# A change to a kernel

A Trainium2 kernel in raw Bass. Each change is traced through the code before it is run; then its result is given, and at the end why.

## The inputs

From the reference program:

~~~python
D_MODEL = 1024
BATCH = 1
SEQ = 128
DEPTH = 2
DEC_BATCH = 1
DEC_SEQ = 256
PAST_LEN = 128
GRID_W = 64
N_MIXERS = 2
N_LAYERS_A = (DEPTH + 1) // 2
N_LAYERS_B = DEPTH // 2
CONV_W = 5
CHUNK = 64
E_A = 2 * D_MODEL
H_A = 4
DH_A = E_A // H_A
QKV_BLOCK = 4
E_B = 2 * D_MODEL
P_B = 64
H_B = E_B // P_B
G_B = 4
HG_B = H_B // G_B
D_STATE = 128
MOE_GROUPS = 4
MOE_EXPERTS = 4
TOP_K_E = 2
D_FF_E = 256
ALPHA = (2.0 * DEPTH) ** 0.25
BETA = (8.0 * DEPTH) ** -0.25
EPS = 1e-5
kernel_name = 'hybrid_mlstm_ssd_hmoe_diffusion_step'
~~~

The reference program's inputs, by name, type and shape:

~~~text
x_prompt: float32 [1, 128, 1024]
x_sample: float32 [1, 256, 1024]
state_mlstm_C: float32 [1, 1, 2, 4, 512, 512]
state_mlstm_n: float32 [1, 1, 2, 4, 512]
state_mlstm_m: float32 [1, 1, 2, 4]
state_ssd: float32 [1, 1, 2, 32, 64, 128]
c: float32 [1, 1024]
c_ctx: float32 [1024]
ada_w: float32 [2, 1024, 6144]
ada_b: float32 [2, 6144]
ln_w: float32 [2, 2, 1024]
ln_b: float32 [2, 2, 1024]
a_w_in: float32 [1, 1024, 4096]
a_conv_w: float32 [1, 5, 2048]
a_conv_b: float32 [1, 2048]
a_w_q: float32 [1, 512, 4, 4]
a_w_k: float32 [1, 512, 4, 4]
a_w_v: float32 [1, 512, 4, 4]
a_w_gates: float32 [1, 6144, 16]
a_b_gates: float32 [1, 16]
a_norm_w: float32 [1, 2048]
a_skip: float32 [1, 2048]
a_w_down: float32 [1, 2048, 1024]
b_w_in: float32 [1, 1024, 5184]
b_conv_w: float32 [1, 5, 3072]
b_conv_b: float32 [1, 3072]
b_dt_bias: float32 [1, 2, 32]
b_a_log: float32 [1, 2, 32]
b_d_skip: float32 [1, 32]
b_norm_w: float32 [1, 2048]
b_w_out: float32 [1, 2048, 1024]
moe_w_rg: float32 [2, 1024, 4]
moe_b_rg: float32 [2, 4]
moe_w_re: float32 [2, 4, 1024, 4]
moe_b_re: float32 [2, 4, 4]
moe_w_gate: float32 [2, 4, 4, 1024, 256]
moe_w_up: float32 [2, 4, 4, 1024, 256]
moe_w_down: float32 [2, 4, 4, 256, 1024]
~~~

## The kernel

This version passes the check below. Parts that the changes do not touch are left out, as marked.

~~~python
from contextlib import ExitStack
import concourse.bass as bass
from concourse import mybir
F32 = mybir.dt.float32
BF16 = mybir.dt.bfloat16
F16 = mybir.dt.float16
U32 = mybir.dt.uint32
ALU = mybir.AluOpType
ACT = mybir.ActivationFunctionType
X = mybir.AxisListType.X
P = 128
TP, TS = 128, 256
# ... lines 13 to 15 left out
D = 1024
# ... lines 17 to 19 left out
DEPTH = 2
# ... lines 21 to 44 left out
FREE = NEXP - FIXED
# ... lines 46 to 53 left out
MSLABS = 42
# ... lines 55 to 59 left out
def program(nc, i_, o_):
    ctx = ExitStack()
    with ctx:
# ... lines 63 to 65 left out
        def sem(name):
            if name not in sems:
                sems[name] = ctx.enter_context(nc.semaphore(name))
            return sems[name]
# ... lines 70 to 81 left out
        mod = sb("mod", DEPTH * 48 * 2)[:, :].rearrange("p (l j v) -> p l j v", l=DEPTH, v=2)
# ... lines 83 to 101 left out
        before = ctx.enter_context(nc.sbuf_tensor("before", [P, P], BF16))
# ... lines 103 to 127 left out
        bst = sm[:, 264:270]
        h_mv = v3(sm[:, 270:294], NT * H)
        h_rs = sm[:, 294:306]
        acs_end = sm[0:64, 306:307]
        arena = sb("arena", ARENA)
        at = [0]
        def region(cols, start=None):
            if start is not None:
                at[0] = start
            a = at[0]
            at[0] += cols
            assert at[0] <= ARENA, at[0]
            return arena[:, a:a + cols], a
        a_xc, _ = region(KE * T, 0)
        a_xc = v3(a_xc, KE)
        xu_r, xu_at = region(KE * W_PAD)
        a_xu = v3(xu_r, KE)
        q_r, _ = region(KE * T)
        a_qT = v3(q_r, KE)
        a_sz = v3(q_r, KE)
        k_r, _ = region(KE * T)
        a_kT = v3(k_r, KE)
        v_r, _ = region(NT * E2)
        a_v = v3(v_r, NT)
        scan_at = at[0]
        e_r, _ = region(2 * 2 * 5 * P)
        a_E = v4(e_r, 2, 2)
        a_pT, _ = region(5 * P)
        a_tmp = v3(region(2 * 512)[0], 2)
        a_kw = v3(region(2 * 512)[0], 2)
        a_cst = v3(region(2 * 512)[0], 2)
        a_cbuf = v3(region(2 * (W_PAD - 2 * PAD), scan_at)[0], 2)
        a_vb = v3(region(2 * T)[0], 2)
        a_bd = region(2 * 3 * P)[0].rearrange("p (s q b c) -> p s q b c", s=2, q=3, c=4)
        a_wq = region(3 * KE * 4)[0].rearrange("p (q k c) -> p q k c", q=3, k=KE)
        blockmask, _ = region(P)
        c_staged = [a_cst[:, i, :] for i in range(2)] + [
            x_tok[:, i // 2, 512 * (i % 2):512 * (i % 2) + 512] for i in range(CST - 2)]
        ada_early = v3(a_cst[:, 0, :], 2)
        ada_rows = lambda s: ada_early[:, s % 2, :]
        hT_free = hT.rearrange("p k t -> p (k t)")
        free = lambda o, n=D: arena[:, o:o + n]
        q_at = KE * T + KE * W_PAD
        gone_at, far_at = KE * T + 4 * D, ARENA - 7 * D
        later = KE * T + 2 * G * T + NT * E2
        e_at = later + NT * E2 + 2 * E2 + ZT * T + 3 * 2 * T + 2 * NT * P + T + 9 * 64
        c_rows = [v3(a, 2) for a in (free(q_at, 2 * D), x_tok.rearrange("p t c -> p (t c)")[:, 0:2 * D], free(far_at + 5 * D, 2 * D), free(e_at, 2 * D), hT_free[:, 0:2 * D])]
        c_products = (free(q_at + 2 * D), x_tok[:, 2, :], free(far_at + 4 * D), free(e_at + 3 * D), free(KE * T + 2 * D))
# ... lines 176 to 182 stand in the diff
        def column_landed(i):
            moe = (32, 32, 32, 16 * (NPAIR // 2))[i % 4] if i >= sum(COLUMNS[0:3]) else 0
            return sem(COLUMN_SEMS[i % 4]), 16 * (i // 4 + 1) + moe
        def column_slot(i):
            place = column_of[i][0]
            own = c_slots[place]
            return own[(i - sum(COLUMNS[0:place])) % len(own)]
        def columns_in(l, j):
            return 16 * len(range(j, sum(COLUMNS[0:3 + 2 * l]), 4))
        def rows_landed(l, t):
            return sem(f"pool_in{t}"), 32 * (l + 1) + columns_in(l, t)
        nrow = e_r[0:32, 0:P]
        a_h = v3(region(NT * E2, xu_at)[0], NT)
        a_rowG = v3(region(4 * T, xu_at)[0][0:H, :], 4)
        a_u = v3(region(2 * T)[0][0:H, :], 2)
        a_lf = v3(region(2 * T)[0][0:H, :], 2)
        a_b = v3(region(2 * T)[0][0:H, :], 2)
        a_nM = v3(region(2 * T)[0][0:H, :], 2)
        a_wi = v3(region(2 * T)[0][0:H, :], 2)
        a_fl = v3(region(2 * T)[0][0:H, :], 2)
        a_a = v3(gates_w[0:H, 0:2 * T], 2)
        a_grow = a_cbuf[0:96, 0, 0:T]
        ACROSS = ((1, 2), (2, 1))
        b_xs = v3(region(KE * T, 0)[0], KE)
        b_bc = v3(region(2 * G * T)[0], 2 * G)
        bx_r, _ = region(NT * E2)
        b_x = v3(bx_r, NT)
        _, y_at = region(NT * E2)
        b_h0 = v3(region(2 * E2)[0], 2)
        z_r, z_at = region(ZT * T)
        b_z = v3(z_r, ZT)
        b_row = region(3 * 2 * T)[0].rearrange("p (s u t) -> p s u t", s=3, u=2)
        xdt_0, _ = region(2 * NT * P)
        b_acs = region(T)[0][0:64, :]
        b_col = region(9 * 64)[0]
        b_E = v4(region(4 * 512)[0], 2, 2)
        b_cb = v4(region(2 * 2 * 512)[0], 2, 2)
        b_inter = region(2 * 2 * 512, y_at + 2 * P * KD)[0].rearrange("p (g t c) -> p g t c", g=2, t=2)
        b_sq = v3(gates_w[:, 0:2 * T], 2)
        b_pre = v3(region(4 * W_PAD, z_at)[0], 4)
        b_cbuf = v3(region(3 * (W_PAD - 2 * PAD))[0], 3)
        assert at[0] <= z_at + ZT * T
        b_dt, b_u, b_l, b_eq, b_es = (v3(region(5 * T, y_at)[0], 5)[0:64, i, :] for i in range(5))
        b_Bt = v3(region(G * P, y_at + 4096)[0], G)
        b_part = region(512)[0]
        xdt_1, _ = region(2 * NT * P)
        assert at[0] <= y_at + NT * E2
        b_xdt = [v4(x, 2, NT) for x in (xdt_0, xdt_1)]
# ... lines 231 to 253 left out
        m_pos, m_p1, m_ge, m_sl = (v3(region(NT * 16)[0], NT) for _ in range(4))
        m_cnt, m_n, m_end, m_base = (region(16)[0] for _ in range(4))
        m_e64 = region(16)[0]
        m_a64, m_more, m_cap = (region(16)[0] for _ in range(3))
        m_key, m_rank, m_top, m_first = (region(FREE)[0] for _ in range(4))
# ... lines 259 to 261 left out
        tmp_r, _ = region(NT * FREE * FREE)
# ... lines 263 to 270 left out
        r_mx, r_mp, r_m1, r_m2, r_gs, r_w1, r_w2, r_e2 = (region(NT)[0] for _ in range(8))
        r_eg, r_ohg, r_t4, r_sel, r_oh1, r_oh2 = (v3(region(NT * 4)[0], NT) for _ in range(6))
# ... lines 273 to 329 left out
        for s in range(8):
# ... lines 331 to 334 left out
            elif 4 <= s < 7:
# ... lines 336 to 373 left out
        def places_of(q):
            return sorted({p for p, _, _ in UNITS[q]})
# ... lines 376 to 418 left out
        for l in range(DEPTH):
# ... lines 420 to 424 left out
            for i in range(OVER):
                j = loop_sem[i]
                w_landed[l, MSLABS + i] = (f"ow_in{j}_{l}", loop_in[j])
# ... lines 428 to 432 left out
        filled = sem("filled")
# ... lines 434 to 458 left out
        def finish(ins, key=None):
# ... lines 460 to 463 left out
        def spend(ins, l, m, key=None):
# ... lines 465 to 487 left out
        def _(pe):
# ... lines 489 to 498 left out
            def ada_turn(s):
                if s == 0:
                    mod_key[0] = claim(pe, "mod", bank=5, freed_at=(sem("mod_ready"), 1))[0]
# ... lines 502 to 518 left out
            def project(stage, kind, ready):
                keys = [claim(pe, stage) for _ in range(2)]
# ... lines 521 to 531 left out
            def project_back(stage, kind, src, ready, at):
                ring_banks[0], next_bank[0] = 6, 0
                held = {}
                def part(half, kp, t):
# ... lines 536 to 547 left out
                    elif t == NT - 1:
# ... lines 549 to 551 left out
                for half in (0, 1):
                    keys = [claim(pe, stage) for _ in range(NT)]
# ... lines 554 to 579 left out
            def moe(l):
                L = f"_{l}"
# ... lines 582 to 648 left out
                def done_with(q, i):
                    p = UNITS[q][i][0]
                    return last_use(q, p) and all(p != later for later, _, _ in UNITS[q][i + 1:])
# ... lines 652 to 716 left out
                with pe.Fori(0, rounds) as p:
                    pe.wait_ge(*occupant[g])
                    for half in (0, 1):
                        pe.wait_ge(sem(f"ow_in{half}" + L), p * loop_in[half] + loop_in[half])
                        for j in range(4):
                            k = 4 * half + j
                            for u, place in enumerate(LOOPED):
                                n = slab_of["gu", place, half]
# ... lines 725 to 742 left out
                    for h, b in ((0, d0), (1, d1)):
                        pe.wait_ge(*occupant[b])
                        for f in (0, 1):
                            for u, place in enumerate(LOOPED):
                                n = slab_of["dn", place, 0]
# ... lines 748 to 772 left out
            pe.wait_ge(sem("csil_ready"), 1)
# ... lines 774 to 855 left out
            for h in range(H):
# ... lines 857 to 860 left out
                for d in range(2):
                    keys = [claim(pe, f"qc{d}") for _ in range(2)]
# ... lines 863 to 926 left out
            def norm_steps(n, rows_at, more):
                def at(stage, i):
                    if (stage, i) == (0, rows_at):
                        gate_rows(n)
                    elif (stage, i) == (2, 7):
                        turn_norm(n, 0, (0, 1))
                    elif (stage, i) == (2, 9):
# ... lines 934 to 952 left out
            def columns():
                pe.wait_ge(sem("brows_ready"), 1)
                key, ps = claim(pe, "bcol")
                for t in range(NT):
                    nc.tensor.transpose(ps[:, 64 * t:64 * t + 64], b_acs[:, P * t:P * t + P], ident[0:64, 0:64])
                    last = nc.tensor.transpose(ps[:, 192 + 64 * t:256 + 64 * t], b_dt[:, P * t:P * t + P],
                                               ident[0:64, 0:64])
                finish(last, key)
                key, ps = claim(pe, "bcol")
                for t in range(NT):
                    last = nc.tensor.transpose(ps[:, 64 * t:64 * t + 64], b_es[:, P * t:P * t + P], ident[0:64, 0:64])
                finish(last, key)
# ... lines 965 to 992 left out
            for i in range(12):
# ... lines 994 to 996 left out
                elif i == 3:
                    columns()
                elif i == 5:
# ... lines 1000 to 1002 left out
                elif i == 6:
# ... lines 1004 to 1043 left out
            for m in range(2 * KE):
# ... lines 1045 to 1067 left out
                if g + 1 < G:
                    if u < 4:
                        cached(g + 1, u, 4 + u % 2)
                    elif u < 6:
# ... lines 1072 to 1088 left out
        def _(sp):
            def weights(l, m):
# ... lines 1091 to 1096 left out
                elif l == 1 and m == 9:
                    sp.wait_ge(sem("summed"), sum(COLUMNS))
                elif l == 0 and m == 5:
                    sp.wait_ge(sem("summed"), sum(COLUMNS[0:3]))
                elif l == 0 and m == 9:
                    sp.wait_ge(sem("gA_ready"), KE)
                elif l == 1 and m == 0:
# ... lines 1104 to 1108 left out
                elif l == 1 and m == 12:
                    sp.wait_ge(sem("x_new"), 2 * NT)
                elif m == 13:
# ... lines 1112 to 1114 left out
                kind, place, half = order[m]
                if place < FIXED:
                    src = gu[l, place, :, half] if kind == "gu" else dn[l, place]
                else:
                    e = bass.ds(at_place[place], 1)
# ... lines 1120 to 1122 left out
            def moe(l):
                L = f"_{l}"
                sp.wait_ge(sem("planned"), 2 * l + 1)
                at_place.clear()
                for m in range(STATIC, MSLABS):
                    kind, place, half = order[m]
                    if place >= FIXED and place not in at_place:
                        o = ORDER + place - FIXED
                        at_place[place] = sp.value_load(plan[0:1, o:o + 1], min_val=0, max_val=NEXP - 1)
# ... lines 1132 to 1137 left out
                with sp.Fori(0, rounds) as p:
                    experts = [sp.value_load(plan[0:1, bass.ds(p * 2 + c, 1)], min_val=0, max_val=NEXP - 1)
                               for c in range(2)]
                    for i in range(OVER):
                        sp.wait_ge(sem("held_used" + L), p * OVER + (i + 1))
                        kind, place, half = order[MSLABS + i]
                        e = bass.ds(experts[LOOPED.index(place)], 1)
# ... lines 1145 to 1184 left out
        def _(pool):
            pl = nc.gpsimd
            n_link = [0]
            def link(ins):
                n_link[0] += 1
                ins.then_inc(sem("pool_step"), 1)
                pool.wait_ge(sem("pool_step"), n_link[0])
            pl.memset(ones[:, :], 1.0)
            pl.memset(csil[:, 2 * KD:], 0.0)
            pl.memset(gates_w[:, 3 * KE * 16:], 0.0)
            pl.memset(route_all[:, DEPTH * KD * 20:], 0.0)
            pl.memset(mean_col[:, :], 1.0 / D)
            pl.memset(before[:, :], 1.0)
            pl.memset(ones_b[:, :], 1.0)
            pl.memset(eps, EPS)
            pl.iota(tok_no[:, 0:NT], pattern=[[P, NT]], base=0, channel_multiplier=1,
                    allow_small_or_imprecise_dtypes=True)
            for j in range(4):
                pl.memset(rank[:, j:j + 1], float(4 - j))
            pl.memset(blockmask[:, :], 1.0)
            pl.memset(strip_f[:, :], 0.0)
            pl.memset(strip_b[:, :], 0.0)
            link(pl.memset(ident[:, :], 0.0))
            link(pl.affine_select(out=ident[:, :], in_=ident[:, :], compare_op=ALU.not_equal, fill=1.0, base=0,
                                  pattern=[[-1, P]], channel_multiplier=1))
            pl.affine_select(out=before[:, :], in_=before[:, :], compare_op=ALU.is_gt, fill=0.0, base=0,
                             pattern=[[1, P]], channel_multiplier=-1)
            pl.affine_select(out=strip_f[:, :], in_=strip_f[:, :], compare_op=ALU.is_ge, fill=-BIG, base=P,
                             pattern=[[-1, 3 * P]], channel_multiplier=1)
            pl.affine_select(out=strip_b[:, :], in_=strip_b[:, :], compare_op=ALU.is_ge, fill=-BIG, base=-P,
                             pattern=[[1, 3 * P]], channel_multiplier=-1)
            link(pl.tensor_tensor(out=pick[:, :], in0=ident[:, 0:32], in1=ident[:, 32:64], op=ALU.add))
            link(pl.tensor_tensor(out=pick[:, :], in0=pick[:, :], in1=ident[:, 64:96], op=ALU.add))
            pl.tensor_tensor(out=pick[:, :], in0=pick[:, :], in1=ident[:, 96:128], op=ALU.add)
            bm = blockmask[:, :].rearrange("p (b c) -> p b c", c=4)
            link(pl.affine_select(out=bm, in_=bm, compare_op=ALU.is_ge, fill=0.0, base=0,
                                  pattern=[[-4, 32], [0, 4]], channel_multiplier=1))
            link(pl.affine_select(out=bm, in_=bm, compare_op=ALU.is_ge, fill=0.0, base=3,
                                  pattern=[[4, 32], [0, 4]], channel_multiplier=-1))
            pl.memset(ones[:, 0:1], 1.0).then_inc(sem("consts"), 1)
            pl.memset(a_cbuf.rearrange("p k t -> p (k t)"), 0.0)
            pl.memset(xu_r, 0.0).then_inc(sem("pads"), 1)
            pool.wait_ge(slab_in[AHEAD % RING], 16 * (AHEAD // RING + 1))
            for dst, name in ((a_wq.rearrange("p q k c -> p (q k c)"), "a_w_qkv"), (gates_w[:, 0:3 * KE * 16], "a_w_gates"),
                              (b_gates[:, :], "a_b_gates"), (m0[:, :], "state_mlstm_m"),
                              (route_all[:, 0:DEPTH * KD * 20], "moe_w_route"), (route_b[:, :], "moe_b_route"),
                              (dt_bias[:, :], "b_dt_bias"), (a_log[:, :], "b_a_log"), (d_skip[:, :], "b_d_skip")):
                pool.dma_start(dst, i_[name]).then_inc(sem("small_in"), 16)
            pool.wait_ge(sem("small_in"), SMALL)
            def columns(place, n0=0, n1=None):
                first = sum(COLUMNS[0:place])
                if n0 == 0:
                    pool.wait_ge(sem("small_in"), SMALL + 16 * place)
                    pool.dma_start(c_rows[place].rearrange("p v k -> p (v k)"),
                                   i_["c_rows"].to_broadcast([P, 2 * D])).then_inc(sem("small_in"), 16)
                for i in range(first + n0, first + (n1 or COLUMNS[place])):
                    _, l, j = column_of[i]
                    if i >= 4:
                        pool.wait_ge(sem("summed"), i + 1 - len(c_slots[place]))
                    if place == 2 and i % 4 == 0:
                        pool.wait_ge(sem("out_mn"), 32)
                    pool.dma_start(column_slot(i), i_["ada_wT"][l, j]).then_inc(column_landed(i)[0], 16)
            columns(0)
# ... lines 1248 to 1261 stand in the diff
                pool.wait_ge(filled, group["xn", 6 * n + 5][1])
                for t in tiles:
                    x = x_tok[:, t, :]
                    link(pl.tensor_tensor(out=x, in0=x, in1=rows[:, 0, :], op=ALU.mult))
                    pl.tensor_tensor(out=x, in0=x, in1=rows[:, 1, :], op=ALU.add).then_inc(sem("x_new"), 1)
            def moe(l):
                L = f"_{l}"
                pool.wait_ge(filled, group["xn", 12 * l + 5][1])
                pl.iota(slot_no[:, :], pattern=[[1, MAXOQ * P]], base=1, channel_multiplier=0,
                        allow_small_or_imprecise_dtypes=True)
                pl.iota(chunk_no[:, :], pattern=[[1, MAXO]], base=0, channel_multiplier=0,
                        allow_small_or_imprecise_dtypes=True)
                pl.iota(m_e64[:, :], pattern=[[CAP, 16]], base=0, channel_multiplier=0,
                        allow_small_or_imprecise_dtypes=True)
                pl.iota(m_lim[:, :], pattern=[[CAP, LIMITS]], base=CAP, channel_multiplier=0,
                        allow_small_or_imprecise_dtypes=True).then_inc(sem("counters"), 1)
                pool.wait_ge(sem("htok_in"), 16 * NT * (l + 1))
                pool.wait_ge(sem("tok_ready"), 3 * l + 1)
                for q in range(1, TURNED):
                    if q == 2:
                        pool.wait_ge(sem("tok_ready"), 3 * l + 2)
                    if q == NPAIR:
                        pool.wait_ge(sem("tok_ready"), 3 * l + 3)
                    if q >= 2:
                        pool.wait_ge(filled, group["txB", TURNED * l + q - 2][1])
                    pool.indirect_dma_start(
                        out=m_xc[:, q % 2, :], out_offset=None, in_=htok[:, :],
                        in_offset=bass.IndirectOffsetOnAxis(tok_at[:, q:q + 1], 0),
                    ).then_inc(sem(f"xc_in{q % 2}"), 16)
                new_x(2 * l, range(NT))
                pool.wait_ge(sem("planned"), 2 * l + 2)
                pool.wait_ge(filled, group["txB", TURNED * l + NPAIR][1])
                rounds = pool.value_load(plan[0:1, ROUNDS:ROUNDS + 1], min_val=1, max_val=MAXOQ)
                at = NPAIR + MAXOQ
                with pool.Fori(0, rounds) as p:
                    pl.tensor_copy(tok_at[:, at:at + 1], tok_at[:, bass.ds(p + NPAIR + 1, 1)]).then_inc(sem("o_at" + L), 1)
                    pool.wait_ge(sem("o_at" + L), p + 1)
                    pl.tensor_tensor(out=m_seen, in0=ident[:, 0:1], in1=ident[:, 0:1], op=ALU.add)
                    pool.indirect_dma_start(
                        out=m_xc[:, 0, :], out_offset=None, in_=htok[:, :],
                        in_offset=bass.IndirectOffsetOnAxis(tok_at[:, at:at + 1], 0),
                    ).then_inc(sem("ox_in" + L), 16)
                    pool.wait_ge(sem("over_pe" + L), p * 4 + 2)
                pool.wait_ge(sem("slots_ready"), l + 1)
                pool.wait_ge(sem("x_new"), 6 * l + NT)
                pool.wait_ge(sem("o_out" + L), rounds * 16 + 16)
                pl.tensor_tensor(out=m_done, in0=ident[:, 0:1], in1=ident[:, 0:1], op=ALU.add)
# ... lines 1309 to 1319 left out
            columns(2)
# ... lines 1321 to 1323 left out
            columns(3, 0, 4)
# ... lines 1325 to 1327 left out
            columns(3, 4)
            pool.wait_ge(sem("summed"), sum(COLUMNS[0:4]))
# ... lines 1330 to 1357 left out
            columns(4)
            moe(1)
        @block.scalar
        def _(act):
            ac = nc.scalar.activation
            n_link = [0]
            def link(ins):
                n_link[0] += 1
                ins.then_inc(sem("act_step"), 1)
                act.wait_ge(sem("act_step"), n_link[0])
# ... lines 1368 to 1371 left out
            ac(csil[:, 0:2 * KD].rearrange("p (k v) -> p v k", v=2), par[:, 0, 96:112].rearrange("p (v k) -> p v k", v=2),
               ACT.Silu).then_inc(sem("csil_ready"), 1)
# ... lines 1374 to 1382 left out
            for k in range(KD):
                for v, (t0, t1) in enumerate(STREAMS):
                    last = ac(hT[:, k, t0:t1], hT[:, k, t0:t1], ACT.Identity, bias=mod[:, 0, k, v:v + 1],
                              scale=mod[:, 0, 8 + k, v:v + 1])
# ... lines 1387 to 1398 left out
            def c_silu(i):
                act.wait_ge(sem("small_in"), SMALL + 16 * (i + 1))
                ac(c_rows[i], c_rows[i], ACT.Silu).then_inc(sem("csil_ready"), 1)
# ... lines 1402 to 1489 left out
            def moe(l):
                L = f"_{l}"
# ... lines 1492 to 1534 left out
                g, x0, _, a, d0, _ = loop_banks[l]
# ... lines 1536 to 1556 left out
            def squared(n, t):
                act.wait_ge(sem("var_ready"), NT * n + t + 1)
                link(ac(m_y[:, 1, t, :], x_tok[:, t, :], ACT.Square, bias=l_mv[:, t, 0:1], accum_out=l_mv[:, t, 1:2]))
# ... lines 1560 to 1685 left out
            scaled(KE - 1)
            rows_kept(2)
            act.wait_ge(read("single"), 5)
            ac(rms, rms, ACT.Sqrt).then_inc(sem("sqrt_ready"), 1)
            norm(2)
            moe(1)
            rows_kept(3)
            for t in range(NT):
                squared(3, t)
            act.wait_ge(sem("out_mn"), 32)
            for s in range(2):
                act.wait_ge(sem(f"out{s}"), 16 * (OUT_C + OUT_S))
            act.wait_ge(sem("c_in"), 16 * (1 + OUT_S))
            act.wait_ge(sem("par_in"), 16 * (2 + OUT_S))
        @block.vector
        def _(dve):
            ve = nc.vector
            n_link = [0]
            def step(ins):
                n_link[0] += 1
                ins.then_inc(sem("dve_step"), 1)
            def settle():
                dve.wait_ge(sem("dve_step"), n_link[0])
            def link(ins):
                step(ins)
                settle()
            def bc(ap, n):
                return ap.unsqueeze(len(ap.shape)).to_broadcast(list(ap.shape) + [n])
            def ada():
                ps = await_bank(dve, "mod", 0)
                link(ve.tensor_tensor(out=mod[:, 0, 0:16, :], in0=ps[:, 0:32].rearrange("p (j v) -> p j v", v=2),
                                      in1=bc(par[:, 0, 0:16], 2), op=ALU.add))
                ve.tensor_scalar(mod[:, 0, 8:16, :], mod[:, 0, 8:16, :], 1.0, None, ALU.add).then_inc(sem("mod_ready"), 1)
            n_summed = [0]
            def summed(place, n):
                rows, products = c_rows[place], c_products[place]
                dve.wait_ge(sem("csil_ready"), place + 2)
                for _ in range(n):
                    i = n_summed[0]
                    n_summed[0] += 1
                    at, l, j = column_of[i]
                    assert at == place
                    dve.wait_ge(*column_landed(i))
                    for v in range(2):
                        ins = ve.scalar_tensor_tensor(out=products, in0=column_slot(i), scalar=1.0, in1=rows[:, v, :],
                                                      op0=ALU.mult, op1=ALU.mult, accum_out=mod[:, l, j, v:v + 1])
                        if not v:
# ... lines 1733 to 1738 stand in the diff
                for s in (8, 32):
                    a, b = max(s, j0), min(s + 8, j1)
                    if a < b:
                        link(ve.tensor_scalar(mod[:, l, a:b, :], mod[:, l, a:b, :], 1.0, None, ALU.add))
            dve.wait_ge(sem("c_in"), 16)
            dve.wait_ge(sem("par_in"), 32)
            ada()
            def conv(c, src, dst, w, ready):
                for j in (0, 1, 3, 4):
                    if j:
                        link(last)
                    last = ve.scalar_tensor_tensor(out=dst, in0=src[:, j:j + W_PAD - 2 * PAD], scalar=w(j), in1=dst,
                                                   op0=ALU.mult, op1=ALU.add)
                last.then_inc(sem(ready), 1)
            for c in range(KE):
                dve.wait_ge(read("in"), c + 1)
                conv(c, a_xu[:, c, :], a_cbuf[:, c % 2, :], lambda j: a_cw(j, c), "conv_ready")
                if 0 < c < 13:
                    summed(0, 1)
            biased(0, 16, 28)
# ... lines 1759 to 1768 stand in the diff
                ps = await_bank(dve, "grow", kind)
                ve.tensor_scalar(a_rowG[:, kind, :], ps[0:H, 0:T], b_gates[:, kind:kind + 1], None,
                                 ALU.add).then_inc(read("grow"), 1)
            dve.wait_ge(read("grow"), 4)
# ... lines 1773 to 1778 stand in the diff
                for d in range(2):
                    for v, (t0, t1) in enumerate(STREAMS):
                        view = (lambda ap, t0=t0, t1=t1: ap[:, t0:t1]) if d == 0 else \
                            (lambda ap, t0=t0, t1=t1: ap[:, t0:t1][:, ::-1])
                        step(f(d, v, view, t1 - t0))
                settle()
            both_ways(lambda d, v, view, n: ve.tensor_tensor_scan(
                out=view(a_b[:, d]), data0=ones[0:H, 0:1].to_broadcast([H, n]), data1=view(a_lf[:, d]), initial=0.0,
                op0=ALU.mult, op1=ALU.add))
            link(ve.tensor_tensor(out=a_a, in0=ig, in1=a_b, op=ALU.subtract))
            both_ways(lambda d, v, view, n: ve.tensor_tensor_scan(
                out=view(a_nM[:, d]), data0=view(a_a[:, d]), data1=view(a_a[:, d]),
                initial=m0[:, d:d + 1] if v else 0.0, op0=ALU.max, op1=ALU.max))
            step(ve.memset(a_wi[:, :, 0:TP], 0.0))
            for d in range(2):
                end = TP - 1 if d == 0 else 0
                step(ve.tensor_tensor(out=m_new[:, d:d + 1], in0=a_b[:, d, end:end + 1], in1=a_nM[:, d, end:end + 1],
# ... lines 1796 to 1801 stand in the diff
            step(ve.tensor_copy(c_wk, ps[:, 72:80]))
            ve.tensor_copy(c_fl.rearrange("p t d h -> p (t d h)"), ps[:, 48:72]).then_inc(read("single"), 1)
            dve.wait_ge(read("single"), 2)
            settle()
            TILES = ((0, 0, P), (1, P, TS), (2, P + TS, TS))
            def strip(d, t):
                s = (strip_f, strip_b)[d]
                return s[:, P:2 * P] if t == 0 else s[:, P:3 * P] if t == 1 else s[:, 0:2 * P]
            def weights(h):
                E = a_E[:, h % 2]
                if h >= 2:
                    dve.wait_ge(filled, group["pT", 2 * h - 3][1])
                for d in range(2):
                    ps = await_bank(dve, "abc", 2 * h + d)
                    for t, o, n in TILES:
                        src = ps[:, 0:TP] if t == 0 else ps[:, TP:T]
                        ins = ve.scalar_tensor_tensor(out=E[:, d, o:o + n], in0=src, scalar=c_nM[:, t, d, h:h + 1],
                                                      in1=strip(d, t), op0=ALU.add, op1=ALU.min)
                    ins.then_inc(read("abc"), 1)
                for t, o, n in TILES:
                    b = await_bank(dve, "sc", 2 * h + min(t, 1))
                    src = b[:, 0:TP] if t == 0 else b[:, TS * (t - 1):TS * t]
                    for d in range(2):
                        if t == 0:
                            dve.wait_ge(sem("e_ready"), 2 * h + d + 1)
                        ins = ve.scalar_tensor_tensor(out=E[:, d, o:o + n], in0=src, scalar=DH ** -0.5,
                                                      in1=E[:, d, o:o + n], op0=ALU.mult, op1=ALU.mult,
                                                      accum_out=den[:, 2 * t + d:2 * t + d + 1])
                        if d and t != 1:
                            ins.then_inc(read("sc"), 1)
                dve.wait_ge(read("sc"), 2 * h + 2)
                ps = await_bank(dve, "qn", h)
                wi = c_wi[:, :, :, h]
                ve.tensor_tensor(out=qn.rearrange("p (t d) -> p t d", d=2),
                                 in0=ps[:, TP:TP + 4].rearrange("p (t d) -> p t d", d=2),
                                 in1=wi, op=ALU.mult).then_inc(read("qn"), 1)
                dve.wait_ge(read("qn"), h + 1)
                settle()
                link(ve.tensor_tensor(out=den[:, 2:6], in0=den[:, 2:6], in1=qn, op=ALU.add))
                link(ve.scalar_tensor_tensor(out=den[:, :], in0=den[:, :], scalar=-1.0, in1=den[:, :], op0=ALU.mult,
                                             op1=ALU.max))
                link(ve.tensor_tensor(out=den.rearrange("p (t d) -> p t d", d=2),
                                      in0=den.rearrange("p (t d) -> p t d", d=2), in1=c_fl[:, :, :, h], op=ALU.max))
                link(ve.reciprocal(rden, den))
                ve.tensor_tensor(out=cwt[:, h, :].rearrange("p (t d) -> p t d", d=2),
                                 in0=rden[:, 2:6].rearrange("p (t d) -> p t d", d=2), in1=wi,
                                 op=ALU.mult).then_inc(sem("cw_ready"), 1)
                for t, o, n in TILES:
# ... lines 1850 to 1897 left out
            summed(2, 4)
            dve.wait_ge(sem("skip_ready"), KE)
            for c in range(KE):
# ... lines 1901 to 1907 left out
                if c in (0, 2, 4, 6):
                    summed(2, 1)
            def columns(n):
                lm, shift = AFTER[n]
                if n:
                    dve.wait_ge(sem("h_act"), 20 * n)
                scale = mod[:, lm, shift + 8:shift + 16, :]
                step(ve.tensor_tensor(out=h_scale, in0=bc(ln_w(n), 2), in1=scale, op=ALU.mult))
                link(ve.tensor_tensor(out=h_bias, in0=bc(ln_b(n), 2), in1=scale, op=ALU.mult))
                link(ve.tensor_tensor(out=h_bias, in0=h_bias, in1=mod[:, lm, shift:shift + 8, :], op=ALU.add))
            def diagonals(n, parts=range(4)):
                l, j = divmod(n, 2)
                j = (16, 40)[j]
                for k in parts:
# ... lines 1922 to 1924 left out
                    ve.tensor_tensor(out=v3(g_diag[:, k % 2, :], 4), in0=ident[:, :].unsqueeze(1).to_broadcast([P, 4, P]),
                                     in1=bc(mod[:, l, j + 4 * half:j + 4 * half + 4, v], P),
# ... lines 1927 to 1938 left out
            def mixed(n, stage):
                columns(n)
# ... lines 1941 to 1968 left out
            def combined(l, t):
# ... lines 1970 to 1977 left out
                link(ve.scalar_tensor_tensor(out=x, in0=x, scalar=ALPHA, in1=y, op0=ALU.mult, op1=ALU.add,
                                             accum_out=l_bst[:, t, 0:1]))
# ... lines 1980 to 2004 left out
            def moe(l):
                L = f"_{l}"
# ... lines 2007 to 2138 left out
                ve.tensor_scalar(plan[0:1, ROUNDS:ROUNDS + 1], m_round[:, 0:1], 1.0, None, ALU.add).then_inc(sem("planned"), 1)
                dve.wait_ge(filled, group["ht", 6 * l + 5][1])
                for t in range(NT):
                    for i, w in enumerate((r_w1, r_w2)):
                        ins = ve.tensor_scalar(w_diag[:, t, i, :], ident[:, :], w[:, t:t + 1], None, ALU.mult)
                ins.then_inc(sem("weighted"), 1)
                acts(0)
                tokens(1)
                for q in range(1, NPAIR):
                    acts(q)
                    tokens(q + 1)
                    result(q - 1)
                    if q == 1:
                        dve.wait_ge(filled, group["tok", 2 * l + 1][1])
                        for t in range(NT):
                            step(ve.tensor_scalar(m_sel2[:, t, :], slot_no[:, :], m_sq[:, 0, t:t + 1], None, ALU.is_equal))
                        settle()
                        for t in range(NT):
                            ins = ve.scalar_tensor_tensor(out=m_sel2[:, t, :], in0=slot_no[:, :], scalar=m_sq[:, 1, t:t + 1],
                                                          in1=m_sel2[:, t, :], op0=ALU.is_equal, op1=ALU.add)
                        ins.then_inc(sem("sel_ready"), 1)
                    if q == 2:
                        ps = await_bank(dve, "tok2", l)
                        ve.tensor_copy(tok_at[:, NPAIR:NPAIR + MAXOQ], ps[:, 0:MAXOQ]).then_inc(sem("tok_ready"), 1)
                result(NPAIR - 1)
                dve.wait_ge(sem("planned"), 2 * l + 2)
                rounds = dve.value_load(plan[0:1, ROUNDS:ROUNDS + 1], min_val=1, max_val=MAXOQ)
                g, _, x1, _, _, d1 = loop_banks[l]
                with dve.Fori(0, rounds) as p:
                    dve.wait_ge(sem("over_act" + L), p * 4 + 1)
                    ve.tensor_tensor(out=m_a[:, 0, :], in0=m_sg[:, 0, :], in1=banks[g][:, FF:2 * FF],
                                     op=ALU.mult).then_inc(sem("over_dve" + L), 1)
                    dve.wait_ge(sem("over_pe" + L), p * 4 + 2)
                    ve.tensor_copy(m_hg[:, 0, 512:1024], banks[x1][:, :]).then_inc(sem("over_dve" + L), 1)
                    dve.wait_ge(sem("held_used" + L), p * OVER + 2 * OVER)
                    dve.wait_ge(sem("m_out0"), 16 * (NPAIR // 2) * (l + 1))
                    dve.wait_ge(sem("o_out" + L), p * 16 + 16)
                    ve.tensor_copy(m_o[:, 0, 512:1024], banks[d1][:, :]).then_inc(sem("over_dve" + L), 1)
                diagonals(2 * l + 1)
                if l == 0:
                    columns(1)
                dve.wait_ge(read("gr"), 8 * l + 8)
                done = (centred, result_rows)[l]
                for t in range(NT):
                    combined(l, t)
                    if t:
                        done(t - 1)
                done(NT - 1)
# ... lines 2187 to 2193 stand in the diff
            moe(0)
            modulated(1)
            summed(3, 4)
            ps = await_bank(dve, "single", 3)
            ve.tensor_scalar(b_dt, ps[0:64, 0:T], dt_bias[:, :], None, ALU.add).then_inc(read("single"), 1)
            dve.wait_ge(read("single"), 4)
            ve.scalar_tensor_tensor(out=b_u, in0=b_dt, scalar=-1.0, in1=b_dt, op0=ALU.mult,
                                    op1=ALU.min).then_inc(sem("softplus_x"), 1)
            dve.wait_ge(sem("softplus_ln"), 2)
            link(ve.tensor_scalar(b_es, b_u, 1.0, None, ALU.add))
            link(ve.tensor_scalar(b_eq, b_es, 1.0, None, ALU.is_equal))
            step(ve.scalar_tensor_tensor(out=b_es, in0=b_es, scalar=-1.0, in1=b_eq, op0=ALU.add, op1=ALU.add))
            link(ve.tensor_tensor(out=b_l, in0=b_l, in1=b_eq, op=ALU.add))
            link(ve.reciprocal(b_es, b_es))
            link(ve.tensor_tensor(out=b_l, in0=b_l, in1=b_es, op=ALU.mult))
            link(ve.tensor_tensor(out=b_l, in0=b_l, in1=b_u, op=ALU.mult))
            link(ve.scalar_tensor_tensor(out=b_dt, in0=b_dt, scalar=0.0, in1=b_l, op0=ALU.max, op1=ALU.add))
            link(ve.tensor_scalar(b_l, b_dt, a_neg[:, :], -1.0, ALU.mult, ALU.mult))
            for d in range(2):
                q = slice(32 * d, 32 * d + 32)
                for t0, t1 in STREAMS:
                    view = (lambda ap: ap[q, t0:t1]) if d == 0 else (lambda ap: ap[q, t0:t1][:, ::-1])
                    step(ve.tensor_tensor_scan(out=view(b_acs), data0=ones[q, 0:1].to_broadcast([32, t1 - t0]),
                                               data1=view(b_l), initial=0.0, op0=ALU.mult, op1=ALU.add))
            settle()
            for d in range(2):
                q = slice(32 * d, 32 * d + 32)
                end = TP - 1 if d == 0 else 0
                ins = ve.tensor_copy(acs_end[q, :], b_acs[q, end:end + 1])
            ins.then_inc(sem("acs_ready"), 1)
            def rows_done():
                dve.wait_ge(sem("row_exps"), 2)
                ve.tensor_tensor(out=b_es[:, 0:TP], in0=b_u[:, 0:TP], in1=b_dt[:, 0:TP],
                                 op=ALU.mult).then_inc(sem("brows_ready"), 1)
            def masked(g, which):
                ps = await_bank(dve, "cb", 2 * g + which)
                for d in range(2):
                    tri = (strip_b, strip_f)[d][:, P:2 * P]
                    for t, q0 in (((0, 0),), ((1, 0), (2, 3 * P)))[which]:
                        ins = ve.scalar_tensor_tensor(out=b_cb[:, g % 2, d, P * t:P * t + P], in0=tri, scalar=-1.0,
                                                      in1=ps[:, q0:q0 + P], op0=ALU.is_ge, op1=ALU.mult)
                    if which:
                        q0 = P * (1, 2)[d]
                        ins = ve.tensor_copy(b_cb[:, g % 2, d, 3 * P:4 * P], ps[:, q0:q0 + P])
                    ins.then_inc(read("cb"), 1)
            def clamped(m):
                c, d = divmod(m, 2)
                dve.wait_ge(sem(f"row_in{m % 3}"), 16 * (m // 3 + 1))
# ... lines 2242 to 2284 left out
            for c in range(24):
# ... lines 2286 to 2288 left out
                if 6 <= c < 10:
                    summed(3, 1)
# ... lines 2291 to 2294 left out
                elif c == 5:
                    column_parts()
                elif c == 11:
                    masked(0, 0)
                    masked(0, 1)
                elif c == 13:
# ... lines 2301 to 2303 left out
            for m in range(2 * KE):
# ... lines 2305 to 2314 left out
                if g + 1 < G:
                    if 1 <= u < 5:
                        cached(g + 1, u - 1)
                    elif u >= 6:
# ... lines 2319 to 2331 left out
            summed(4, 12)
            diagonals(2, (2, 3))
            summed(4, 2)
            ps = await_bank(dve, "single", 4)
            ve.tensor_scalar(rms, ps[:, 0:NT], float(D) / E2, EPS, ALU.mult, ALU.add).then_inc(read("single"), 1)
            summed(4, 10)
# ... lines 2338 to 2343 left out
_INS = ["x", "x_turned", "ln_rows", "par", "ada_w", "ada_wT", "c_rows", "state_mlstm_C", "state_mlstm_m", "state_ssd", "a_w_in", "a_w_qkv", "a_w_gates", "a_b_gates",
# ... lines 2345 to 2348 left out
def kernel(**inputs):
# ... lines 2350 to 2353 left out
    arrays, ins, outs = {}, {}, {}
# ... lines 2355 to 2364 left out
    def columns(*parts):
        a = np.concatenate([p.reshape(-1, P) for p in parts]).T
        return np.concatenate([a, np.zeros((P, P - a.shape[1]), np.float32)], axis=1)
    x = np.concatenate([f("x_prompt")[0], f("x_sample")[0]])
    laid = {
# ... lines 2370 to 2372 left out
        "par": np.concatenate([
            columns(f("ada_b"), f("c_ctx"), f("c")),
            columns(f("a_conv_w"), f("a_conv_b"), f("a_norm_w"), f("a_skip")),
            columns(f("ln_w"), f("ln_b"), f("b_conv_b"), f("b_norm_w")),
            columns(f("b_conv_w")),
            columns(f("state_mlstm_n")[0, 0])], axis=1),
        "ada_w": tiles(f("ada_w")[0][:, 0:2 * D]),
        "ada_wT": f("ada_w").transpose(0, 2, 1).reshape(DEPTH, 48, P, D),
        "c_rows": np.concatenate([f("c_ctx").reshape(1, D), f("c").reshape(1, D)], axis=1),
# ... lines 2382 to 2406 left out
        ins[name] = nc.dram_tensor("in_" + name, a.shape, mybir.dt.from_np(a.dtype), kind="ExternalInput").ap()
# ... lines 2408 to 2412 left out
~~~

## The check

Each version is built for the chip and then run in the instruction-level simulator with its race detector on. The run must end, and the outputs must be finite and agree with the reference within bounds. A version can fail by a data race, a semaphore race, a deadlock, NaN or inf, wrong values, a read of memory that it has not written, or a refusal by the build. The simulator fills memory that was never written with NaN and refuses most reads of bytes that still belong to an earlier tile.

## Change 1, to the kernel above

~~~diff
--- before.py
+++ after.py
@@ -176,7 +176,7 @@
         c_slots = [[free(o + D * i) for i in range(n)] for o, n in ((q_at + 3 * D, 4), (ARENA - 7 * D // 2, 3), (far_at, 4))]
         c_slots.append([free(o) for o in (later - D, later + 2 * P * KD, e_at - T - 9 * 64 - 2 * NT * P - 2 * T, e_at + 2 * D)])
         c_slots.append([free(gone_at), free(gone_at + D), hT_free[:, 2 * D:3 * D], free(ARENA - 12 * MSLAB)])
-        COLUMNS = (12, 8, 28, 8, 24)
+        COLUMNS = (12, 9, 27, 8, 24)
         column_of = [(place, l, j) for place, (l, j) in zip(
             [p for p, n in enumerate(COLUMNS) for _ in range(n)], [divmod(2 * KD + i, 48) for i in range(80)])]
         COLUMN_SEMS = ("pool_in0", "pool_in1", "pool_in2", "xc_in0")
@@ -1248,14 +1248,15 @@
             for c in range(KE):
                 if c == 2:
                     columns(1, 0, 3)
-                elif c % 2 == 0 and 4 <= c < 4 + 2 * (COLUMNS[1] - 3):
-                    columns(1, c // 2 + 1, c // 2 + 2)
                 if c >= 2:
                     pool.wait_ge(filled, group["vT", c - 2][1])
                 for q in range(3):
                     ins = pl.tensor_tensor(out=a_bd[:, c % 2, q], in0=a_wq[:, q, c, :].unsqueeze(1).to_broadcast([P, 32, 4]),
                                            in1=bm, op=ALU.mult)
                 ins.then_inc(sem("bd_ready"), 1)
+                if c % 2 == 0 and c >= 6:
+                    columns(1, c // 2, c // 2 + 1)
+            columns(1, 8)
             def new_x(n, tiles):
                 rows = ln_rows if n % 2 else ln_early
                 pool.wait_ge(sem("ln_in"), 16 * (n + 1))
@@ -1733,6 +1734,21 @@
                             link(ins)
                     ins.then_inc(sem("summed"), 1)
                     dve.wait_ge(sem("summed"), i + 1)
+            def summed_row(place, v):
+                i = n_summed[0]
+                _, l, j = column_of[i]
+                if v == 0:
+                    dve.wait_ge(sem("csil_ready"), place + 2)
+                    dve.wait_ge(*column_landed(i))
+                ins = ve.scalar_tensor_tensor(out=c_products[place], in0=column_slot(i), scalar=1.0,
+                                              in1=c_rows[place][:, v, :], op0=ALU.mult, op1=ALU.mult,
+                                              accum_out=mod[:, l, j, v:v + 1])
+                if v == 0:
+                    link(ins)
+                else:
+                    ins.then_inc(sem("summed"), 1)
+                    dve.wait_ge(sem("summed"), i + 1)
+                    n_summed[0] += 1
             def biased(l, j0, j1):
                 link(ve.tensor_tensor(out=mod[:, l, j0:j1, :], in0=mod[:, l, j0:j1, :],
                                       in1=bc(par[:, 0, 48 * l + j0:48 * l + j1], 2), op=ALU.add))
@@ -1759,10 +1775,10 @@
             for c in range(KE):
                 ps = await_bank(dve, "kT", c)
                 ve.tensor_copy(a_kT[:, c, :], ps[:, 0:T]).then_inc(read("kT"), 1)
+                if c > 1:
+                    summed_row(1, c % 2)
                 ps = await_bank(dve, "v", c)
                 ve.tensor_copy(a_v[:, :, P * c:P * c + P], v3(ps[:, 0:T], NT)).then_inc(read("v"), 1)
-                if c in (1, 3, 5, 7, 9, 11, 13, 14):
-                    summed(1, 1)
             ps = await_bank(dve, "single", 0)
             ve.tensor_copy(a_grow, ps[0:96, 0:T]).then_inc(read("single"), 1)
             for kind in range(4):
@@ -1773,6 +1789,7 @@
             ig, fg = a_rowG[:, 0:4:2, :], a_rowG[:, 1:4:2, :]
             ve.scalar_tensor_tensor(out=a_u, in0=fg, scalar=-1.0, in1=fg, op0=ALU.mult,
                                     op1=ALU.min).then_inc(sem("softplus_x"), 1)
+            summed(1, 1)
             dve.wait_ge(sem("softplus_ln"), 1)
             link(ve.scalar_tensor_tensor(out=a_lf, in0=fg, scalar=0.0, in1=a_u, op0=ALU.min, op1=ALU.subtract))
             def both_ways(f):
@@ -1796,6 +1813,7 @@
                                       op=ALU.add))
             link(ve.scalar_tensor_tensor(out=a_fl, in0=a_nM, scalar=-1.0, in1=a_b, op0=ALU.mult, op1=ALU.subtract))
             ve.tensor_scalar(a_nM, a_nM, -1.0, None, ALU.mult).then_inc(sem("gate_m"), 1)
+            summed(1, 1)
             ps = await_bank(dve, "single", 1)
             link(ve.tensor_scalar(c_wi.rearrange("p t d h -> p (t d h)"), ps[:, 32:48], DH ** -0.5, None, ALU.mult))
             step(ve.tensor_copy(c_nM.rearrange("p t d h -> p (t d h)"), ps[:, 0:24]))
@@ -2187,7 +2205,7 @@
             dve.wait_ge(sem("out_mn"), 32)
             dve.wait_ge(sem("x_in"), 16 * (MAXOQ + 1))
             diagonals(0)
-            summed(2, 20)
+            summed(2, 19)
             biased(0, 28, 48)
             biased(1, 0, 16)
             mixed(0, "yA")
~~~

### Trace

1. Hunks in order.
- `COLUMNS` goes from (12, 8, 28, 8, 24) to (12, 9, 27, 8, 24). It feeds `column_of`, `column_slot`, `column_landed`, `columns_in` and the `sum(COLUMNS...)` waits.
- Pool: the single place-1 loads move behind the `a_bd` build (c = 6, 8, ..., 14), and `columns(1, 8)` follows the loop.
- DVE: new `summed_row(place, v)` handles one row of a column.
- DVE k/v loop: `summed_row(1, c % 2)` for c > 1 replaces `summed(1, 1)` at eight values of c.
- DVE: one `summed(1, 1)` after `softplus_x`, another after `gate_m`.
- DVE: `summed(2, 20)` becomes `summed(2, 19)`.

2. Totals. The sum is 12+9+27+8+24 = 80, matching `range(80)`. The first three sum to 48 as before, so `columns_in`, the `moe` offset of `column_landed`, and the SP wait on `sum(COLUMNS[0:3])` keep their values. Place 1 is now i = 12..20, place 2 is i = 21..47, and place 3 starts at 48.

3. DVE counts. With KE = E2/P = 16, c = 2..15 makes 14 calls of `summed_row`, which is seven columns, i = 12..18. `n_summed` moves only on v = 1. The two `summed(1, 1)` take 19 and 20, so `assert at == place` holds. Place 2 has `summed(2, 4)`, four at c in (0, 2, 4, 6), then 19: 27, so i ends at 47. The index (l, j) is `divmod(16 + i, 48)`, so i = 47 is l = 1, j = 15, and `biased(0, 28, 48)` and `biased(1, 0, 16)` still find their columns finished. This closes.

4. Pool counts. c = 2 loads 12, 13, 14. c = 6 loads `columns(1, 3, 4)` = 15; c = 8, 10, 12, 14 load 16, 17, 18, 19; `columns(1, 8)` has `n1` None, hence index 8 alone, i = 20. Nothing is skipped or loaded twice.

5. Do Pool and DVE wait in a cycle? The slot wait is `summed >= i + 1 - 3`. i = 15 needs 13, given at DVE c = 3; i = 17 needs 15, given at c = 7; i = 19 needs 17, given at c = 11; i = 20 needs 18, given at c = 13. DVE needs column 15 at its c = 8, and Pool issues it after building `a_bd` for c = 6. DVE needs 18 at c = 14, and Pool issues that at c = 12 after DVE c = 9. Each Pool wait now follows the `bd_ready` of its own c and needs only a much earlier DVE trip. No cycle appears in the printed lines.

6. Neighbouring DVE instructions. `summed_row` with v = 0 ends in `link(ins)`; with v = 1 it waits for its own `summed` increment. Products are therefore not rewritten while an earlier write is in flight. The operands are SBUF, as in `summed`. `csil_ready >= 3` is asked first at c = 2 instead of c = 1, which is later. This closes.

7. Place-1 buffers live longer: `c_rows[1]` and its products are in `x_tok`, the slots near the arena's end. `c_staged` reuses `x_tok` and `a_cst`. Is that reuse ordered behind i = 20? The lines that use `c_staged` are left out, so this stays undecided. DVE itself finishes i = 20 before `weights(h)`.

8. Place 2 starts at 21 now. Which lines depend on the old start of 20? In Pool's `columns`:
`if place == 2 and i % 4 == 0:`
`    pool.wait_ge(sem("out_mn"), 32)`
Before the change the first trip was i = 20 and 20 % 4 = 0, so the wait came before any place-2 column was loaded. Now the first trips are 21, 22, 23 with remainders 1, 2, 3: no `out_mn` wait. The wait arrives only at i = 24.

9. Which slots do those write? `column_slot` uses `(i - sum(COLUMNS[0:place])) % len(own)`, so 21 takes slot 0, 22 slot 1, 23 slot 2, and 24 slot 3. Formerly `i % 4 == 0` coincided exactly with slot 0 (20, 24, 28, ...). The guard thus protected slot 0, at `far_at = ARENA - 7 * D`, and has become attached to slot 3.

10. What does slot 0 share bytes with? `nrow = e_r[0:32, 0:P]` sits at `scan_at`. From `scan_at` the scan regions are 2560 (`a_E`) + 640 (`a_pT`) + 3 × 1024 = 6272 columns, ending after `a_cst`. The value of ARENA is left out. If `a_cst` ends the arena, `far_at` = `scan_at` + 6272 - 7168 = `scan_at` - 896, and slot 0 spans `scan_at` - 896 to `scan_at` + 128. Its last 128 columns are then exactly the 128 columns of `nrow`. Slot 1 begins just past it. That fits a guard needed for slot 0 alone, and the name `out_mn` with a count of 32 fits two output DMAs, of m and n, one of which would read `nrow`.

11. Does another printed wait stand in for it? Column 21 has `summed >= 21 + 1 - 4` = 18, reached in the k/v loop, long before the state is written out. The `small_in` wait in front of the rows load, `SMALL + 32`, counts only Pool's own loads. DVE waits on `out_mn` just before `summed(2, 19)`, after it has already consumed eight place-2 columns, so it does not hold back the load. Lines 1309 to 1319, before `columns(2)`, are left out; they may order the heads' use of `a_E`, but an `out_mn` wait there would have left the guard in `columns` without purpose.

12. Would shared queues help? The Trainium skill's DMA page says that two DMAs through the same engine are not ordered, and that the issuing engine must wait on the first one's completion semaphore. The load of column 21 comes from Pool with no such wait for the output of n. The write to slot 0 and the read of `nrow` (or the engine write filling it) are left unordered.

13. Remaining checks. `column_landed` uses the global i, so semaphore and count agree on both sides: 21 uses `pool_in1` at 16 × 6. Place-2 slot reuse waits `summed >= i - 3`, correct for four slots whatever the start. Places 3 and 4 keep their starts.

14. Weighing. Totals, bias ranges and the Pool/DVE handshake close. The fault is the `i % 4 == 0` guard, which no longer covers slot 0's first load at i = 21. What remains uncertain is ARENA's value and the omitted waits before `columns(2)`; the exact 128-column fit makes the overlap likely. The forecast is a data race between the load of column 21 and the output of the mLSTM state, with a lesser doubt over the omitted uses of `c_staged` of step 7.

Verdict before the run: it fails with a data race (chance of passing: 13 in 100).

### Result

The version failed with a data race.

~~~text
RaceCondition: Single-core race (core 0)
WRITE(arena) without proper synchronization with prior op WRITE(arena) which is DVE instruction #320, but this WRITE is only synchronized with DVE instructions through #318. The current op is SDMA packets on SWDGE queue 0 (qPoolDynamic) engines 0,1,2,3,4,5,6,7,8,9,10,11,12,13,14,15 (#33 on engine 0).
Prior Instruction I-8538 : DVE TensorCopy wait:S[filled]>=219 out=[dt.float32@arena_set+30848:[[37120, 32], [1, 128]]] in=[dt.float32@bank6_set:[[512, 32], [1, 128]]]  update:S[single_read]++1
Current Instruction I-5633 :  PL DMACopy wait:S[summed]>=18 out=[dt.float32@arena_set+29952:[[37120, 128], [1, 1024]]] in=[dt.float32@in_ada_wT_set+4849664:[[1024, 128], [1, 1024]]] queue=qPoolDynamic mode=Copy oob_is_err=True cce_op=AluOpType.bypass single_packet=False ant_dge_precooked=False  update:S[pool_in1]+=16
~~~

## Trying a fix

Steps 8 to 11 found it: column 21's load (`pool_in1`, `summed` 18) writes 29952 to 30976, over `nrow`, which DVE #320 writes from 30848. The guard must follow slot 0, so its remainder is counted from `first`, whatever `COLUMNS` says.

~~~diff
--- before.py
+++ after.py
@@ -1242,5 +1242,5 @@
                     if i >= 4:
                         pool.wait_ge(sem("summed"), i + 1 - len(c_slots[place]))
-                    if place == 2 and i % 4 == 0:
+                    if place == 2 and (i - first) % 4 == 0:
                         pool.wait_ge(sem("out_mn"), 32)
                     pool.dma_start(column_slot(i), i_["ada_wT"][l, j]).then_inc(column_landed(i)[0], 16)
~~~

Column 21 now waits for `out_mn` at 32, so its load follows both the `nrow` write and its output; slot 0 is guarded again on every reuse. The wait stands before the first place-2 load, as in the passing kernel, so no new cycle is expected. Counts are untouched. The remaining doubt is the longer life of place 1: column 20 ends in slot 2, over `a_cst`, and the lines that use `c_staged` are left out. Chance of passing: 83 in 100.

The patched version passed the check.

The run confirms that counting the remainder from `first` closes the race, and it reports no other fault; the patched version was not run on a chip. This cures the fault and keeps all of the change. The first place-2 load that the wait holds back is column 21's; the load of `c_rows[2]` goes out before it, as in the kernel above. The waits after column 21's are redundant, as in the kernel above, since Pool has already passed that count. `column_landed` keeps `i % 4` rightly, because it picks a semaphore by global index.

## Why change 1 failed

The deciding rule is the checker's: two writes to the same bytes need an order. In the kernel above place 2 started at i = 20, and 20 % 4 = 0 put the `out_mn` wait before slot 0's first load. The Trainium skill's DMA page likewise makes the semaphore wait the author's ordering, so a chip could corrupt `nrow` or column 21.

The trace in hindsight. Steps 8 to 10 decided it.

Step 14 forecast another pair than the one reported: "between the load of column 21 and the output of the mLSTM state". The message pairs the load with the DVE TensorCopy that fills `nrow`; step 12 had named that write as an alternative.

The result settles step 10's assumption: the arena row is 37120, and 30848 + 6272 = 37120. It also settles step 11, which guessed at left-out lines: whatever they hold orders DVE only through #318. On step 7's doubt over `c_staged`, the patched version keeps the place-1 sums as they are and ran without a race.

Step 5 overstates that "Each Pool wait now follows the `bd_ready` of its own c": the waits in `columns(1, 0, 3)` at c = 2 still stand before that trip's `a_bd` build, and they need only place-0 columns.

Step 7 followed place 1's longer life only to `c_staged` and missed that `c_rows[2]` (35072 to 37119) lies over its slots 1 and 2. The patched version adds no wait there and passed, so left-out lines likely order that load.

To carry over. When a count that sets the start of a numbered range changes, recheck every modulo test on the global index: here `i % 4 == 0` had stood for slot 0 only because place 2 began at a multiple of 4.
